# A change to a kernel

A Trainium2 kernel in raw Bass. Each change is traced through the code before it is run; then its result is given, and at the end why.

## The inputs

From the reference program:

~~~python
D_MODEL = 1024
BATCH = 1
SEQ = 512
DEPTH = 2
SB_HEADS = 8
SB_HEAD_DIM = 64
SB_WIDTH = SB_HEADS * SB_HEAD_DIM
DIFF_HEADS = 4
DIFF_QK_DIM = 64
DIFF_V_DIM = 2 * DIFF_QK_DIM
DIFF_QK_WIDTH = DIFF_HEADS * 2 * DIFF_QK_DIM
DIFF_V_WIDTH = DIFF_HEADS * DIFF_V_DIM
ROPE_THETA = 500000.0
ROT_DIM = DIFF_QK_DIM // 4
Q_BLOCK = 128
IN_COLS = 3 * SB_WIDTH + 2 * DIFF_QK_WIDTH + DIFF_V_WIDTH + 2 * D_MODEL
PEER_HEADS = 8
PEER_N_KEYS = 128
PEER_N_EXPERTS = PEER_N_KEYS * PEER_N_KEYS
PEER_TOPK = 16
PEER_QUERY_DIM = 256
PEER_HALF_DIM = PEER_QUERY_DIM // 2
PEER_CHUNK = 128
NORM_EPS = 1e-6
kernel_name = "hybrid_sb_diffattn_peer_adaln"
_drawn_inputs = setup_inputs
def setup_inputs(seed: int = 0) -> dict:
    key = jax.random.key(seed)
    ks = jax.random.split(key, 20)
    f32 = jnp.float32
    D = D_MODEL
    nrm = lambda k, shape, s: jax.random.normal(k, shape, f32) * s
    return {
        "x": nrm(ks[0], (BATCH, SEQ, D), 1.0),
        "c": nrm(ks[1], (BATCH, D), 1.0),
        "norm1_g": 1.0 + nrm(ks[2], (DEPTH, D), 0.02),
        "norm2_g": 1.0 + nrm(ks[3], (DEPTH, D), 0.02),
        "ada_w": nrm(ks[4], (DEPTH, D, 6 * D), 0.5 * D ** -0.5),
        "ada_b": nrm(ks[5], (DEPTH, 6 * D), 0.02),
        "w_in": nrm(ks[6], (DEPTH, D, IN_COLS), D ** -0.5),
        "gate_b": nrm(ks[7], (DEPTH, 2 * D), 0.02),
        "diff_lambda": nrm(ks[8], (DEPTH, 4, DIFF_QK_DIM), 0.1),
        "diff_subln_g": 1.0 + nrm(ks[9], (DEPTH, DIFF_V_DIM), 0.02),
        "w_branch_sb": nrm(ks[10], (DEPTH, SB_WIDTH, D), SB_WIDTH ** -0.5),
        "w_branch_diff": nrm(ks[11], (DEPTH, DIFF_V_WIDTH, D), DIFF_V_WIDTH ** -0.5),
        "w_out": nrm(ks[12], (DEPTH, D, D), D ** -0.5),
        "peer_wq": nrm(ks[13], (DEPTH, D, PEER_HEADS * PEER_QUERY_DIM), D ** -0.5),
        "peer_subkeys": nrm(ks[14], (DEPTH, PEER_HEADS, 2, PEER_N_KEYS, PEER_HALF_DIM), PEER_HALF_DIM ** -0.5),
        "peer_u": nrm(ks[15], (DEPTH, PEER_N_EXPERTS, D), D ** -0.5),
        "peer_v": nrm(ks[16], (DEPTH, PEER_N_EXPERTS, D), 1.0),
        "final_g": 1.0 + nrm(ks[17], (D,), 0.02),
    }
def setup_inputs(seed=0):
    import zlib
    import numpy as np
    out = dict(_drawn_inputs(seed))
    spreads = {}
    factors = {'gate_b': 4.031, 'diff_subln_g': 3.279, 'final_g': 2.872}
    for name, (base, spread) in spreads.items():
        noise = np.random.default_rng([zlib.crc32(name.encode()), seed]).standard_normal(out[name].shape)
        drawn = base * np.exp(spread * noise) if base else spread * noise
        out[name] = __import__('jax').numpy.asarray(drawn.astype(out[name].dtype))
    for name, factor in factors.items():
        out[name] = (out[name] * factor).astype(out[name].dtype)
    return out
~~~

## The kernel

This version passes the check below. Parts that the changes do not touch are left out, as marked.

~~~python
import math
from contextlib import ExitStack
import numpy as np
import concourse.bass as bass
from concourse import mybir
F32 = mybir.dt.float32
U32 = mybir.dt.uint32
ALU = mybir.AluOpType
ACT = mybir.ActivationFunctionType
AX = mybir.AxisListType
P = 128
D = 1024
KD = D // P
SEQ = 512
CH = SEQ // P
DEPTH = 2
HD = 64
TURNS = 4
MT = D // P
N_KEYS = 128
N_EXPERTS = N_KEYS * N_KEYS
HEADS = 8
TOPK = 16
EPS = 1e-6
ROT = 16
ROPE_THETA = 500000.0
SCALE = 1.0 / math.sqrt(HD)
MOD_BLOCKS = 6 * D // 512
FIRST_BLOCKS = 4
TURN_BLOCKS = MOD_BLOCKS // TURNS
GATE1, SHIFT2, GAIN2, GATE2, SHIFT1, GAIN1 = range(6)
RING = 8
GCH = 2
UNITS = HEADS * GCH
ROWS = 2 * TOPK
DT0 = GCH * P
ND = CH - GCH
NT = ND * P
TILES = N_KEYS
HALF = TILES // 2
STREAM = 4
STREAMED = 2 * TILES
BATCH = 8
P_ACT = 6
NB = NT // BATCH
BLOCKS = 4
G_START = 302
LOWEST = -3.0e38
LAM_INIT = [0.8 - 0.6 * math.exp(-0.3 * i) for i in range(DEPTH)]
IDENT, NEG_UPPER, NEG_ONES, STRICT, NEG_MASK, ROPE_PERM = range(6)
N_CONST = 6
Y_BANK = [6, 0, 6, 0]
OUT_BANK = [0, 2, 4, 0]
TR_BANK = [0, 2, 4, 2]
A_WQKV = 0
A_SOFT = 6144
A_W = 7168
A_QKV = 8192
A_L = 12288
A_P = 16384
A_WT = 18432
A_YN = 19456
A_ROPE = 19712
A_YSB = 20736
A_YD = 22784
A_MERGED = 24832
A_SIG = 28928
A_WOUT = 8192
A_MW = 0
A_ADAW = 24832
A_ACC = 28928
A_BIAS = 30464
A_RING = 0
A_QW = 20736
A_QST = 23040
A_OUT_TMP = 24064
A_ACT = 8192
A_SC0 = 24576
A_STREAM = 24832
A_H2 = 28928
A_Q1 = 30976
A_ONEHOT = 32512
A_TOPK = 33024
A_ADAW2 = 32256
ARENA = 34304
def build(nc, io, out):
    with ExitStack() as ctx:
        def sb(name, shape, dt=F32):
            return ctx.enter_context(nc.sbuf_tensor(name, shape, dt))
        def sem(name):
            return ctx.enter_context(nc.semaphore(name))
        ps = ctx.enter_context(nc.psum_tensor("ps", [P, 8, 512], F32))
        x = sb("x_res", [P, CH, D])
        hT = sb("hT", [P, KD, SEQ])
        mod = sb("mod", [P, 6, D])
        g_row = sb("g_row", [P, D])
        h_row = sb("h_row", [P, D])
        const = sb("const", [P, N_CONST, P])
        ones = sb("ones", [P, P])
        cos_t = sb("cos_t", [P, SEQ])
        sin_t = sb("sin_t", [P, SEQ])
        c_raw = sb("c_raw", [P, KD])
        c_sig = sb("c_sig", [P, KD])
        c_act = sb("c_act", [P, KD])
# ... lines 105 to 123 left out
        def part(at, *dims):
            n = int(np.prod(dims))
            v = arena[:, at:at + n]
            if len(dims) == 2:
                v = v.rearrange("p (a b) -> p a b", a=dims[0])
            if len(dims) == 3:
                v = v.rearrange("p (a b c) -> p a b c", a=dims[0], b=dims[1])
            return v
# ... lines 132 to 139 left out
        L = part(A_L, 2, CH, SEQ)
# ... lines 141 to 143 left out
        rope_tmp = part(A_ROPE, 2, SEQ)
# ... lines 145 to 159 left out
        act_t = part(A_ACT, HALF, NT)
        stream = part(A_STREAM, STREAM, D)
        u_turned = mod[:, SHIFT1:GAIN1 + 1, :]
        sc0 = part(A_SC0, 2, N_KEYS)
        h2 = part(A_H2, CH, D)
        p1 = mod[:, SHIFT1:GAIN1 + 1, :]
        q1 = part(A_Q1, 2, BATCH * HALF)
        onehot = part(A_ONEHOT, 2 * TOPK, TOPK)
        gsc = x[:, :, :].rearrange("p c d -> p (c d)").rearrange("p (a b c d) -> p a b c d", a=GCH, b=HEADS, c=2)
        dsc = mod[:, GAIN2, :].rearrange("p (a b c d) -> p a b c d", a=2, b=ND, c=2)
        peer_sum = mod[:, 0:GCH, :]
        pre = g_row[:, 0:ND * 3 * P].rearrange("p (a b c) -> p a b c", a=ND, b=3)
        pqgT = h_row[:, 0:3 * NT].rearrange("p (a b) -> p a b", a=3)
        at = [A_TOPK]
        def small(*dims):
            v = part(at[0], *dims)
            at[0] += int(np.prod(dims))
            assert at[0] <= ARENA
            return v
# ... lines 179 to 202 left out
        iota = sb("iota", [P, P])
        expert0 = sb("expert0", [P, DEPTH])
        x_dram = nc.dram_tensor("x_scratch", (P, CH, D), F32, kind="Internal").ap()
        mod_dram = nc.dram_tensor("mod_scratch", (P, 2, D), F32, kind="Internal").ap()
        S = {n: sem(n) for n in (
            "c_in const_in x_in c_sig_done c_act_done zeros_done layer_done small_in lam_summed lam_exped g_in "
            "norm_gain bias_in mod_mm mod_evac acc_done sq_done sq2_done norm_h tr_done hT_ev "
            "q_ev k_ev v_ev dqraw_ev dkraw_ev dv_mm dv_ev rope_mm dq_ready dk_ready "
            "z_done  ln_done L_done b_done w_exp w_masked pv_done ysb_ev "
            "s_done max_done p_exp dw_done wt_done wt_ev y_done y_sq yn_done yt_done yd_ev "
            "sig_done merged_done wout_in wo_done x_upd "
            "query0_done qst0_ev sc0_done sc0_ev query_done qst_ev sc_done sc_ev topk_done gate_exp dots_done gelu_done "
            "row_used st_used ut_done ut_ev a_used a_ev iota_mm iota_ev td_done exp_t_done pre_done pt_done pq_ev p_done q_done g_done gm_done "
            "x_out x_back out_sq out_ready out_done "
            "parked_act parked_dve parked_pool parked_pe parked_sp").split()}
        ada_in = [sem(f"ada_in{i}") for i in range(3)]
# ... lines 219 to 221 left out
        m_mm = [sem(f"m_mm{i}") for i in range(2)]
        q_in = [sem(f"q_in{i}") for i in range(2)]
        row_in = [sem(f"row_in{i}") for i in range(RING)]
        st_in = [sem(f"st_in{i}") for i in range(STREAM)]
        def C(n):
            return const[:, n, :]
        def qcols(kb):
            return SEQ - P * kb
        block = ctx.enter_context(nc.Block())
        @block.sync
        def _(sp):
            def park():
                sp.sem_inc(S["parked_sp"], 1)
            sp.dma_start(c_raw[:, :], io["c"]).then_inc(S["c_in"], 16)
            def load_constants():
                sp.dma_start(const[:, :, :], io["const"]).then_inc(S["const_in"], 16)
                sp.dma_start(cos_t[:, :], io["cos"]).then_inc(S["const_in"], 16)
                sp.dma_start(sin_t[:, :], io["sin"]).then_inc(S["const_in"], 16)
                sp.dma_start(iota16[:, :], io["iota16"].partition_broadcast(P)).then_inc(S["const_in"], 16)
                sp.dma_start(x[:, :, :], io["x"].rearrange("(c p) d -> p c d", p=P)).then_inc(S["x_in"], 16)
            def load_half(half, slot):
                sp.dma_start(ada_w[slot], io["ada_w"][bass.ds(half, 1)]
                             .rearrange("a p k n -> p (a k) n")).then_inc(ada_in[slot], 16)
# ... lines 245 to 258 left out
            with sp.Fori(0, DEPTH) as l:
# ... lines 260 to 319 left out
                def load_u(tile, slot):
                    sp.dma_start(stream[:, slot, :], io["u"][bass.ds(tile * P, P), :]).then_inc(st_in[slot], 16)
                def load_v(tile, slot):
                    sp.dma_start(stream[:, slot, :], io["v"][bass.ds(tile * P, P), :]).then_inc(st_in[slot], 16)
                def first_u(half):
                    for s in range(STREAM):
                        sp.wait_ge(S["st_used"], TILES * l + HALF * half + s + 1)
                        park()
                        load_u(l * TILES + HALF * half + s, s)
                def more_u(tile0, n):
                    with sp.Fori(0, n // STREAM) as r:
                        for s in range(STREAM):
                            tile = l * TILES + tile0 + STREAM * r + s
                            sp.wait_ge(S["ut_done"], 2 * TILES * l + 2 * (tile0 - STREAM + 1 + s) + 2 * STREAM * r)
                            park()
                            load_u(tile, s)
                def all_v(half):
                    for s in range(STREAM):
                        sp.wait_ge(S["ut_done"], 2 * TILES * l + 2 * (HALF * half + HALF - STREAM + s + 1))
                        park()
                        load_v(l * TILES + HALF * half + s, s)
                    with sp.Fori(1, HALF // STREAM) as r:
                        for s in range(STREAM):
                            tile = l * TILES + HALF * half + STREAM * r + s
                            sp.wait_ge(S["st_used"], tile + 1)
                            park()
                            load_v(tile, s)
# ... lines 347 to 362 left out
                first_u(1)
                more_u(HALF + STREAM, HALF - STREAM)
                all_v(1)
                sp.wait_ge(S["gm_done"], 2 * NB * l + 2 * NB + 2)
                park()
                sp.dma_start(mod[:, SHIFT1:GAIN1 + 1, :], mod_dram[:, :, :]).then_inc(S["x_back"], 16)
                sp.wait_ge(S["topk_done"], UNITS * l + UNITS)
                park()
                sp.dma_start(x[:, :, :], x_dram[:, :, :]).then_inc(S["x_back"], 16)
            sp.wait_ge(S["layer_done"], DEPTH + 1)
            park()
# ... lines 374 to 379 left out
        def _(pe):
            def park():
                pe.sem_inc(S["parked_pe"], 1)
# ... lines 383 to 389 left out
            pe.sem_inc(S["st_used"], STREAM)
            pe.sem_inc(S["a_used"], 2)
            def mod_block(n, slot):
                pe.wait_ge(S["acc_done"], 2 * n + 2)
                pe.wait_ge(S["mod_evac"], n)
                pe.matmul(ps[:, 6, :], ones[:, :], mod_acc[:, slot, :], start=True, stop=True).then_inc(S["mod_mm"], 1)
# ... lines 396 to 447 left out
            def turn_u(l, half, tile):
                n = TILES * l + HALF * half + tile
                slot = tile % STREAM
                pe.wait_ge(st_in[slot], 1024 * l + 512 * half + 16 * (tile // STREAM) + 16)
                for h in range(2):
                    pe.wait_ge(S["ut_ev"], 2 * n + h + 1)
                    for k in range(4):
                        kk = 4 * h + k
                        last = pe.transpose(ps[:, 4 + h, k * P:(k + 1) * P], stream[:, slot, kk * P:(kk + 1) * P], C(IDENT))
                    last.then_inc(S["ut_done"], 1)
            def act_tile(l, half, tile):
                n = TILES * l + HALF * half + tile
                if tile % 2 == 0:
                    pe.wait_ge(S["a_ev"], HALF * l + HALF // 2 * half + tile // 2 + 1)
                pe.wait_ge(S["ut_ev"], 2 * n + 4)
                for k in range(KD):
                    last = pe.matmul(ps[:, 6 + tile // 2 % 2, tile % 2 * NT:(tile % 2 + 1) * NT],
                                     u_turned[:, tile % 2, k * P:(k + 1) * P], hT[:, k, DT0:SEQ],
                                     start=(k == 0), stop=(k == KD - 1))
                last.then_inc(S["a_used"], 1)
            def act_tiles(l, half, first, end):
                for tile in range(first, end):
                    if tile + 1 < HALF:
                        turn_u(l, half, tile + 1)
                    act_tile(l, half, tile)
            def turn_picks(l):
                pe.wait_ge(S["a_ev"], HALF * l + HALF // 2 + 2)
                pe.wait_ge(S["pre_done"], l + 1)
                for c in range(ND):
                    for m in range(3):
                        last = pe.transpose(ps[:, 6 + c, m * P:(m + 1) * P], pre[:, c, m, :], C(IDENT))
                    last.then_inc(S["pt_done"], 1)
            def gate_maps(l, half):
                with pe.Fori(0, NB // 2) as g:
                    for s in range(2):
                        b = 2 * NB * l + NB * half + 2 * g + s
                        pe.wait_ge(S["p_done"], b + 1)
                        pe.wait_ge(S["q_done"], b + 1)
                        pe.wait_ge(S["gm_done"], b + 1)
                        for t in range(BATCH):
                            last = pe.matmul(ps[:, 6 + s, t * HALF:(t + 1) * HALF], p1[:, s, t * P:(t + 1) * P],
                                             q1[:, s, t * HALF:(t + 1) * HALF], start=True, stop=True)
                        last.then_inc(S["g_done"], 1)
            def value_tiles(l, half):
                pe.wait_ge(S["gm_done"], 2 * NB * l + NB * half + NB + 2)
                for e in range(HALF):
                    slot = e % STREAM
                    pe.wait_ge(st_in[slot], 1024 * l + 512 * half + 16 * (e // STREAM) + 272)
                    for c in range(ND):
                        for n in range(2):
                            last = pe.matmul(ps[:, 2 * c + n, :], act_t[:, e, c * P:(c + 1) * P],
                                             stream[:, slot, n * 512:(n + 1) * 512],
                                             start=(half == 0 and e == 0), stop=(half == 1 and e == HALF - 1))
                    last.then_inc(S["st_used"], 1)
# ... lines 502 to 507 left out
            def key_products(i, ks):
                for k in ks:
                    last = pe.matmul(ps[:, 1, :], w_qkv[:, 1, k, :], hT[:, k, :], start=(k == 0), stop=(k == KD - 1))
                return last
# ... lines 512 to 642 left out
            with pe.Fori(0, DEPTH) as l:
# ... lines 644 to 690 left out
                        act_tiles(l, 0, 8 * hd, 8 * hd + 8)
                act_tiles(l, 0, 8 * (HEADS - 2), HALF)
                turn_picks(l)
                gate_maps(l, 0)
                value_tiles(l, 0)
                turn_u(l, 1, 0)
                act_tiles(l, 1, 0, HALF)
                gate_maps(l, 1)
                value_tiles(l, 1)
        @block.scalar
        def _(act):
            def park():
                act.sem_inc(S["parked_act"], 1)
# ... lines 704 to 713 left out
            act.sem_inc(S["a_ev"], 2)
            act.sem_inc(S["ut_ev"], 2)
# ... lines 716 to 722 left out
            def square_sum(ch):
                act.activation(h_row[:, :], x[:, ch, :], ACT.Square, accum_out=ss[:, ch:ch + 1])
                act.drain()
# ... lines 726 to 770 left out
            def act_evac(l, half, pair):
                act.wait_ge(S["a_used"], TILES * l + HALF * half + 2 * pair + 4)
                act.activation(act_t[:, 2 * pair:2 * pair + 2, :].rearrange("p a n -> p (a n)"), ps[:, 6 + pair % 2, :],
                               ACT.Gelu).then_inc(S["a_ev"], 1)
            def gates(l, j):
                act.wait_ge(S["topk_done"], UNITS * l + j + 1)
                act.activation(gexp[:, j % 2, :], best[:, j % 2, :], ACT.Exp, bias=nbest[:, j % 2:j % 2 + 1],
                               accum_out=gsum[:, j % 2:j % 2 + 1]).then_inc(S["gate_exp"], 1)
            def gates_t(l, i):
                act.wait_ge(S["td_done"], HEADS * ND * l + 4 * i + 4)
                act.activation(gexp_t, less_t[:, i % 2, :, :], ACT.Exp).then_inc(S["exp_t_done"], 1)
            def gelu_dots(l, j):
                act.wait_ge(S["dots_done"], UNITS * l + j + 1)
                act.activation(gel[:, j % 2, :], dots[:, j % 2, :], ACT.Gelu).then_inc(S["gelu_done"], 1)
            def picks_out(l):
                for c in range(ND):
                    act.wait_ge(S["pt_done"], ND * l + c + 1)
                    act.copy(pqgT[:, :, c * P:(c + 1) * P],
                             ps[:, 6 + c, 0:3 * P].rearrange("p (a n) -> p a n", a=3)).then_inc(S["pq_ev"], 1)
                act.drain()
            def p_batch(l, half, b):
                s = b % 2
                act.wait_ge(S["g_done"], 2 * NB * l + NB * half + b + G_START - 1)
                park()
                for t in range(P_ACT):
                    n = BATCH * b + t
                    act.activation(p1[:, s, t * P:(t + 1) * P], iota[:, :], ACT.Abs, bias=pqgT[:, 1, n:n + 1], scale=-1.0)
                act.drain()
                act.activation(p1[:, s, 0:P_ACT * P], p1[:, s, 0:P_ACT * P], ACT.Relu, bias=1.0,
                               scale=-1.0).then_inc(S["p_done"], 1)
            def unit_gates(l, j):
                gates(l, j)
                gelu_dots(l, j)
            def u_out(l, half, tile):
                n = TILES * l + HALF * half + tile
                act.wait_ge(S["a_used"], n + 1)
                park()
                for h in range(2):
                    act.wait_ge(S["ut_done"], 2 * n + h + 1)
                    act.copy(u_turned[:, tile % 2, h * 512:(h + 1) * 512], ps[:, 4 + h, :]).then_inc(S["ut_ev"], 1)
            def act_tile(l, half, tile):
                if tile + 1 < HALF:
                    u_out(l, half, tile + 1)
                if tile % 2 == 1:
                    act_evac(l, half, tile // 2)
            def channel_mix(l):
                for hd in range(HEADS):
                    stage_query(l, hd, 0)
                    stage_query(l, hd, 1)
                    stage_scores(l, hd)
                    if hd == 0:
                        u_out(l, 0, 0)
                    if hd % 2 == 0 and hd > 0:
                        gates_t(l, hd // 2 - 1)
                    if hd % 2 == 1:
                        unit_gates(l, hd // 2)
                    if hd < HEADS - 2:
                        for tile in range(8 * hd, 8 * hd + 8):
                            act_tile(l, 0, tile)
                for tile in range(8 * (HEADS - 2), HALF):
                    if tile == HALF - 4:
                        gates_t(l, BLOCKS - 1)
                    act_tile(l, 0, tile)
                picks_out(l)
                for b in range(NB):
                    p_batch(l, 0, b)
                for j in range(4, 7):
                    unit_gates(l, j)
                u_out(l, 1, 0)
                for tile in range(HALF):
                    if tile % 13 == 12 or tile == 2:
                        unit_gates(l, 7 + (tile + 1) // 13)
                    act_tile(l, 1, tile)
                for b in range(NB):
                    p_batch(l, 1, b)
                    if b == 2:
                        unit_gates(l, 12)
                for j in range(13, UNITS):
                    unit_gates(l, j)
            def mix(i, t):
# ... lines 851 to 946 left out
        def _(pool):
            def park():
                pool.sem_inc(S["parked_pool"], 1)
            with pool.Fori(0, DEPTH) as l:
                with pool.Fori(0, TURNS) as t:
                    i = l * TURNS + t
                    for u in range(2 * CH):
                        pool.wait_ge(S["w_exp"], 8 * i + u + 1)
                        park()
                        pool.affine_select(out=w_att[:, u % 2, 0:P], in_=w_att[:, u % 2, 0:P], compare_op=ALU.is_gt,
                                           fill=0.0, base=0, pattern=[[1, P]], channel_multiplier=-1
                                           ).then_inc(S["w_masked"], 1)
                def block(n, table, j):
                    for k in range(TOPK):
                        r = TOPK * n + k
                        pool.wait_ge(S["row_used"], UNITS * ROWS * l + r + 1)
                        park()
                        pool.indirect_dma_start(out=ring[:, r % RING, :], out_offset=None, in_=table,
                                                in_offset=bass.IndirectOffsetOnAxis(ap=idx[:, j % 4, k:k + 1], axis=0)
                                                ).then_inc(row_in[r % RING], 16)
                for j in range(UNITS):
                    pool.wait_ge(S["topk_done"], l * UNITS + j + 1)
                    park()
                    block(max(2 * j - 1, 0), io["u"], j)
                    if j > 0:
                        block(2 * j, io["v"], j - 1)
                block(2 * UNITS - 1, io["v"], UNITS - 1)
        @block.vector
        def _(dve):
            def park():
                dve.sem_inc(S["parked_dve"], 1)
# ... lines 978 to 981 left out
                dve.memset(lam_rest[:, i:i + 1], 1.0 - LAM_INIT[i])
                dve.memset(expert0[:, i:i + 1], float(i * N_EXPERTS))
            for name, n in (("layer_done", 1), ("norm_gain", 1), ("dq_ready", 1), ("dk_ready", 1),
                            ("merged_done", 2), ("row_used", RING), ("gm_done", 2), ("g_done", G_START)):
                dve.sem_inc(S[name], n)
            dve.memset(bias_first, 0.0).then_inc(S["zeros_done"], 1)
            dve.wait_ge(S["c_sig_done"], 1)
# ... lines 989 to 1024 left out
            def rope(i, which, raw, dst, bank, done):
                if which:
                    dve.wait_ge(S["dkraw_ev"], i + 1)
                else:
                    dve.wait_ge(S["dqraw_ev"], i + 1)
                dve.tensor_tensor(rope_tmp[:, 0, :], raw, cos_t[:, :], ALU.mult)
                dve.wait_ge(S["rope_mm"], 2 * i + which + 1)
                dve.tensor_tensor(rope_tmp[:, 1, :], ps[:, bank, :], sin_t[:, :], ALU.mult)
                dve.drain()
                dve.tensor_tensor(dst, rope_tmp[:, 0, :], rope_tmp[:, 1, :], ALU.add).then_inc(S[done], 1)
                dve.drain()
            def mix(i, t):
# ... lines 1037 to 1103 left out
            def top_keys(src):
                top8([s_top[:, c, :] for c in range(2)], [i_top[:, c, :] for c in range(2)],
                     [src[:, c, :] for c in range(2)], [sc_work[:, c, :] for c in range(2)])
# ... lines 1107 to 1113 left out
            def split_picks():
                dve.tensor_scalar(pos_hl[:, 0, :], pos[:, :], 4, None, ALU.logical_shift_right)
                dve.tensor_scalar(pos_hl[:, 1, :], pos[:, :], 15, None, ALU.bitwise_and)
                dve.drain()
# ... lines 1118 to 1133 left out
            def topk(l, j):
                par = j % 2
                top_keys(sc0 if j == 0 else gsc[:, par, j // 2, :, :])
                top_sums(best[:, par, :])
                split_picks()
                read_picks(sel_f)
                pick_rows(l, j)
            def topk_dense(l, head, c):
                dve.wait_ge(S["sc_ev"], 2 * (l * HEADS + head) + 4)
                park()
                top_keys(dsc[:, head % 2, c, :, :])
                top_sums(best_t)
                split_picks()
                read_picks(pre[:, c, 0:2, head * TOPK:(head + 1) * TOPK])
                dve.tensor_scalar(less_t[:, head // 2 % 2, 2 * c + head % 2, :], best_t, best_t[:, 0:1], None,
                                  ALU.subtract).then_inc(S["td_done"], 1)
            def gates_dense(l, i):
                dve.wait_ge(S["exp_t_done"], BLOCKS * l + i + 1)
                park()
                dve.tensor_reduce(gsum_t, gexp_t, AX.X, ALU.add)
                dve.drain()
                dve.reciprocal(rsum_t, gsum_t)
                dve.drain()
                return dve.tensor_tensor(pre[:, :, 2, 2 * i * TOPK:2 * (i + 1) * TOPK].rearrange("p c (h k) -> p c h k", h=2),
                                         gexp_t.rearrange("p (c h) k -> p c h k", c=ND),
                                         rsum_t.rearrange("p (c h) -> p c h", c=ND).unsqueeze(3)
                                         .broadcast_to([P, ND, 2, TOPK]), ALU.mult)
# ... lines 1161 to 1167 left out
            def rows(l, first, end):
                for n in range(first, end):
                    block, k = n // TOPK, n % TOPK
                    row = ring[:, n % RING, :]
                    of_u = block == 0 or block % 2 == 1 and block < 2 * UNITS - 1
                    j = (block + 1) // 2 if of_u else min(block // 2 - 1, UNITS - 1) + block // (2 * UNITS - 1)
                    if k == 0 and not of_u:
                        gate_rows(l, j)
                        if j + 2 < UNITS:
                            topk(l, j + 2)
                    dve.wait_ge(row_in[n % RING], 1024 * l + 16 * (n // RING) + 16)
                    if of_u:
                        dve.tensor_tensor_reduce(row, row, h2[:, j % 2, :], 1.0, 0.0, ALU.mult, ALU.add,
                                                 dots[:, j % 2, k:k + 1]).then_inc(S["row_used"], 1)
                        if k == TOPK - 1:
                            dve.drain().then_inc(S["dots_done"], 1)
                    else:
                        total = peer_sum[:, j % 2, :]
                        dve.scalar_tensor_tensor(total, row, coef[:, k:k + 1], total,
                                                 ALU.mult, ALU.add).then_inc(S["row_used"], 1)
                        dve.drain()
            def q_batch(l, half, b):
                s, of = b % 2, slice(BATCH * b, BATCH * (b + 1))
                dve.wait_ge(S["g_done"], 2 * NB * l + NB * half + b + G_START - 1)
                park()
                n = BATCH - P_ACT
                dve.tensor_tensor(p1[:, s, P_ACT * P:BATCH * P].rearrange("p (t i) -> p t i", t=n),
                                  iota[:, :].unsqueeze(1).broadcast_to([P, n, P]),
                                  pqgT[:, 1, BATCH * b + P_ACT:BATCH * (b + 1)].unsqueeze(2).broadcast_to([P, n, P]),
                                  ALU.is_equal)
                q = q1[:, s, :].rearrange("p (t i) -> p t i", t=BATCH)
                dve.tensor_tensor(q, iota[:, half * HALF:(half + 1) * HALF].unsqueeze(1).broadcast_to([P, BATCH, HALF]),
                                  pqgT[:, 0, of].unsqueeze(2).broadcast_to([P, BATCH, HALF]), ALU.is_equal)
                dve.drain()
                dve.tensor_tensor(q, q, pqgT[:, 2, of].unsqueeze(2).broadcast_to([P, BATCH, HALF]),
                                  ALU.mult).then_inc(S["q_done"], 1)
            def gate_batch(l, half, b):
                dve.wait_ge(S["g_done"], 2 * NB * l + NB * half + b + G_START + 1)
                park()
                acts = act_t[:, :, BATCH * b:BATCH * (b + 1)]
                dve.tensor_tensor(acts, acts, ps[:, 6 + b % 2, 0:BATCH * HALF].rearrange("p (t i) -> p i t", t=BATCH),
                                  ALU.mult).then_inc(S["gm_done"], 1)
            def gate_maps(l, half, block):
                for b in range(NB):
                    q_batch(l, half, b)
                    if b >= 1:
                        gate_batch(l, half, b - 1)
                    if b % 2 == 1:
                        n = TOPK * block + b // 2
                        rows(l, n, n + 1)
                gate_batch(l, half, NB - 1)
            def channel_mix(l):
                dve.wait_ge(S["tr_done"], 4 * CH * l + 4 * CH)
                park()
                for hd in range(HEADS):
                    rows(l, 16 * hd, 16 * hd + 8)
                    topk_dense(l, hd, 0)
                    rows(l, 16 * hd + 8, 16 * hd + 16)
                    topk_dense(l, hd, 1)
                    if hd == 0:
                        topk(l, 1)
                    if hd % 2 == 0 and hd > 0:
                        gates_dense(l, hd // 2 - 1)
                gates_dense(l, BLOCKS - 1).then_inc(S["pre_done"], 1)
                dve.wait_ge(S["pq_ev"], ND * l + ND)
                park()
                gate_maps(l, 0, 8)
                rows(l, 16 * 9, 16 * 25)
                dve.wait_ge(S["a_ev"], HALF * l + HALF + 2)
                park()
                gate_maps(l, 1, 25)
                rows(l, 16 * 26, 16 * 32)
            def add_to_x(l):
                dve.wait_ge(S["x_back"], 32 * l + 32)
                park()
                for c in range(GCH):
                    dve.tensor_tensor(peer_sum[:, c, :], peer_sum[:, c, :], mod[:, GATE2, :], ALU.mult)
                dve.wait_ge(S["st_used"], TILES * l + TILES + STREAM)
                park()
                for c in range(ND):
                    dve.tensor_tensor(h2[:, c, :], ps[:, 2 * c:2 * c + 2, :].rearrange("p a n -> p (a n)"),
                                      mod[:, GATE2, :], ALU.mult)
                dve.drain()
                for c in range(GCH):
                    dve.tensor_tensor(x[:, c, :], x[:, c, :], peer_sum[:, c, :], ALU.add)
                for c in range(ND):
                    dve.tensor_tensor(x[:, GCH + c, :], x[:, GCH + c, :], h2[:, c, :], ALU.add)
# ... lines 1255 to 1330 left out
    half = ROT // 2
# ... lines 1332 to 1336 left out
    cos_t, sin_t = np.ones((P, SEQ), np.float32), np.zeros((P, SEQ), np.float32)
# ... lines 1338 to 1341 left out
def lay_out(a):
    L = DEPTH
# ... lines 1344 to 1369 left out
def kernel(**inputs):
# ... lines 1371 to 1375 left out
    arrays, io = {}, {}
    for name, a in laid.items():
        a = np.ascontiguousarray(a)
        arrays[f"in_{name}_dram"] = a
        io[name] = nc.dram_tensor(f"in_{name}_dram", a.shape, mybir.dt.from_np(a.dtype), kind="ExternalInput").ap()
    out = nc.dram_tensor("out_dram", (1, SEQ, D), F32, kind="ExternalOutput").ap()
# ... lines 1382 to 1385 left out
~~~

## The check

Each version is built for the chip and then run in the instruction-level simulator with its race detector on. The run must end, and the outputs must be finite and agree with the reference within bounds. A version can fail by a data race, a semaphore race, a deadlock, NaN or inf, wrong values, a read of memory that it has not written, or a refusal by the build. The simulator fills memory that was never written with NaN and refuses most reads of bytes that still belong to an earlier tile.

## Change 1, to the kernel above

~~~diff
--- before.py
+++ after.py
@@ -45,6 +45,10 @@
 NB = NT // BATCH
 BLOCKS = 4
 G_START = 302
+G_BANK = [6, 4]
+KEPT = 4
+KEEP0 = 16 * 23
+KEEP1 = 16 * 27
 LOWEST = -3.0e38
 LAM_INIT = [0.8 - 0.6 * math.exp(-0.3 * i) for i in range(DEPTH)]
 IDENT, NEG_UPPER, NEG_ONES, STRICT, NEG_MASK, ROPE_PERM = range(6)
@@ -97,8 +101,8 @@
         h_row = sb("h_row", [P, D])
         const = sb("const", [P, N_CONST, P])
         ones = sb("ones", [P, P])
-        cos_t = sb("cos_t", [P, SEQ])
-        sin_t = sb("sin_t", [P, SEQ])
+        cs = sb("cos_sin", [P, 2, SEQ])
+        cos_t, sin_t = cs[:, 0, :], cs[:, 1, :]
         c_raw = sb("c_raw", [P, KD])
         c_sig = sb("c_sig", [P, KD])
         c_act = sb("c_act", [P, KD])
@@ -163,13 +167,14 @@
         sc0 = part(A_SC0, 2, N_KEYS)
         h2 = part(A_H2, CH, D)
         p1 = mod[:, SHIFT1:GAIN1 + 1, :]
-        q1 = part(A_Q1, 2, BATCH * HALF)
+        q1 = [cs[:, :, :].rearrange("p a n -> p (a n)"), part(A_Q1, D)]
+        kept = [hT[:, 2 * s:2 * s + 2, 0:NT] for s in range(KEPT)]
         onehot = part(A_ONEHOT, 2 * TOPK, TOPK)
         gsc = x[:, :, :].rearrange("p c d -> p (c d)").rearrange("p (a b c d) -> p a b c d", a=GCH, b=HEADS, c=2)
         dsc = mod[:, GAIN2, :].rearrange("p (a b c d) -> p a b c d", a=2, b=ND, c=2)
         peer_sum = mod[:, 0:GCH, :]
         pre = g_row[:, 0:ND * 3 * P].rearrange("p (a b c) -> p a b c", a=ND, b=3)
-        pqgT = h_row[:, 0:3 * NT].rearrange("p (a b) -> p a b", a=3)
+        pqgT = h_row[:, :].rearrange("p (a b) -> p a b", a=4)
         at = [A_TOPK]
         def small(*dims):
             v = part(at[0], *dims)
@@ -203,6 +208,7 @@
         iota = sb("iota", [P, P])
         expert0 = sb("expert0", [P, DEPTH])
         x_dram = nc.dram_tensor("x_scratch", (P, CH, D), F32, kind="Internal").ap()
+        gate_dram = nc.dram_tensor("gate_scratch", (P, NB, BATCH * HALF), F32, kind="Internal").ap()
         mod_dram = nc.dram_tensor("mod_scratch", (P, 2, D), F32, kind="Internal").ap()
         S = {n: sem(n) for n in (
             "c_in const_in x_in c_sig_done c_act_done zeros_done layer_done small_in lam_summed lam_exped g_in "
@@ -212,7 +218,7 @@
             "s_done max_done p_exp dw_done wt_done wt_ev y_done y_sq yn_done yt_done yd_ev "
             "sig_done merged_done wout_in wo_done x_upd "
             "query0_done qst0_ev sc0_done sc0_ev query_done qst_ev sc_done sc_ev topk_done gate_exp dots_done gelu_done "
-            "row_used st_used ut_done ut_ev a_used a_ev iota_mm iota_ev td_done exp_t_done pre_done pt_done pq_ev p_done q_done g_done gm_done "
+            "row_used st_used ut_done ut_ev a_used a_ev iota_mm iota_ev td_done exp_t_done pre_done pt_done pq_ev p_done q_done g_done gm_done gs_done kept_used "
             "x_out x_back out_sq out_ready out_done "
             "parked_act parked_dve parked_pool parked_pe parked_sp").split()}
         ada_in = [sem(f"ada_in{i}") for i in range(3)]
@@ -222,6 +228,8 @@
         m_mm = [sem(f"m_mm{i}") for i in range(2)]
         q_in = [sem(f"q_in{i}") for i in range(2)]
         row_in = [sem(f"row_in{i}") for i in range(RING)]
+        kept_out = [sem(f"kept_out{i}") for i in range(KEPT)]
+        kept_in = [sem(f"kept_in{i}") for i in range(KEPT)]
         st_in = [sem(f"st_in{i}") for i in range(STREAM)]
         def C(n):
             return const[:, n, :]
@@ -235,8 +243,8 @@
             sp.dma_start(c_raw[:, :], io["c"]).then_inc(S["c_in"], 16)
             def load_constants():
                 sp.dma_start(const[:, :, :], io["const"]).then_inc(S["const_in"], 16)
-                sp.dma_start(cos_t[:, :], io["cos"]).then_inc(S["const_in"], 16)
-                sp.dma_start(sin_t[:, :], io["sin"]).then_inc(S["const_in"], 16)
+                sp.dma_start(cos_t, io["cos"]).then_inc(S["const_in"], 16)
+                sp.dma_start(sin_t, io["sin"]).then_inc(S["const_in"], 16)
                 sp.dma_start(iota16[:, :], io["iota16"].partition_broadcast(P)).then_inc(S["const_in"], 16)
                 sp.dma_start(x[:, :, :], io["x"].rearrange("(c p) d -> p c d", p=P)).then_inc(S["x_in"], 16)
             def load_half(half, slot):
@@ -338,6 +346,13 @@
                         sp.wait_ge(S["ut_done"], 2 * TILES * l + 2 * (HALF * half + HALF - STREAM + s + 1))
                         park()
                         load_v(l * TILES + HALF * half + s, s)
+                    if half == 0:
+                        with sp.Fori(0, NB // KEPT) as r:
+                            for s in range(KEPT):
+                                sp.wait_ge(S["gs_done"], NB * l + KEPT * r + s + 3)
+                                park()
+                                sp.dma_start(gate_dram[:, bass.ds(KEPT * r + s, 1), :]
+                                             .rearrange("p a (b n) -> p (a b) n", b=2), kept[s]).then_inc(kept_out[s], 16)
                     with sp.Fori(1, HALF // STREAM) as r:
                         for s in range(STREAM):
                             tile = l * TILES + HALF * half + STREAM * r + s
@@ -363,9 +378,11 @@
                 first_u(1)
                 more_u(HALF + STREAM, HALF - STREAM)
                 all_v(1)
-                sp.wait_ge(S["gm_done"], 2 * NB * l + 2 * NB + 2)
+                sp.wait_ge(S["a_used"], TILES * l + TILES + 2)
                 park()
                 sp.dma_start(mod[:, SHIFT1:GAIN1 + 1, :], mod_dram[:, :, :]).then_inc(S["x_back"], 16)
+                sp.dma_start(cos_t, io["cos"]).then_inc(S["x_back"], 16)
+                sp.dma_start(sin_t, io["sin"]).then_inc(S["x_back"], 16)
                 sp.wait_ge(S["topk_done"], UNITS * l + UNITS)
                 park()
                 sp.dma_start(x[:, :, :], x_dram[:, :, :]).then_inc(S["x_back"], 16)
@@ -477,20 +494,25 @@
                     for m in range(3):
                         last = pe.transpose(ps[:, 6 + c, m * P:(m + 1) * P], pre[:, c, m, :], C(IDENT))
                     last.then_inc(S["pt_done"], 1)
-            def gate_maps(l, half):
+            def gate_maps(l):
                 with pe.Fori(0, NB // 2) as g:
                     for s in range(2):
-                        b = 2 * NB * l + NB * half + 2 * g + s
+                        b = NB * l + 2 * g + s
                         pe.wait_ge(S["p_done"], b + 1)
                         pe.wait_ge(S["q_done"], b + 1)
                         pe.wait_ge(S["gm_done"], b + 1)
+                        pe.wait_ge(S["gs_done"], b + 1)
                         for t in range(BATCH):
-                            last = pe.matmul(ps[:, 6 + s, t * HALF:(t + 1) * HALF], p1[:, s, t * P:(t + 1) * P],
-                                             q1[:, s, t * HALF:(t + 1) * HALF], start=True, stop=True)
+                            last = pe.matmul(ps[:, G_BANK[s] + t // 4, t % 4 * P:(t % 4 + 1) * P],
+                                             p1[:, s, t * P:(t + 1) * P], q1[s][:, t * P:(t + 1) * P], start=True, stop=True)
                         last.then_inc(S["g_done"], 1)
             def value_tiles(l, half):
-                pe.wait_ge(S["gm_done"], 2 * NB * l + NB * half + NB + 2)
+                if half == 0:
+                    pe.wait_ge(S["gm_done"], NB * l + NB + 2)
+                    pe.wait_ge(S["gs_done"], NB * l + NB + 2)
                 for e in range(HALF):
+                    if half == 1 and e % (HALF // 2) == 0:
+                        pe.wait_ge(S["kept_used"], 2 * NB * l + NB * (e // (HALF // 2)) + NB + KEPT)
                     slot = e % STREAM
                     pe.wait_ge(st_in[slot], 1024 * l + 512 * half + 16 * (e // STREAM) + 272)
                     for c in range(ND):
@@ -691,11 +713,10 @@
                         act_tiles(l, 0, 8 * hd, 8 * hd + 8)
                 act_tiles(l, 0, 8 * (HEADS - 2), HALF)
                 turn_picks(l)
-                gate_maps(l, 0)
+                gate_maps(l)
                 value_tiles(l, 0)
                 turn_u(l, 1, 0)
                 act_tiles(l, 1, 0, HALF)
-                gate_maps(l, 1)
                 value_tiles(l, 1)
         @block.scalar
         def _(act):
@@ -784,20 +805,34 @@
                 act.activation(gel[:, j % 2, :], dots[:, j % 2, :], ACT.Gelu).then_inc(S["gelu_done"], 1)
             def picks_out(l):
                 for c in range(ND):
+                    of = slice(c * P, (c + 1) * P)
                     act.wait_ge(S["pt_done"], ND * l + c + 1)
-                    act.copy(pqgT[:, :, c * P:(c + 1) * P],
-                             ps[:, 6 + c, 0:3 * P].rearrange("p (a n) -> p a n", a=3)).then_inc(S["pq_ev"], 1)
+                    act.copy(pqgT[:, 0:3, of], ps[:, 6 + c, 0:3 * P].rearrange("p (a n) -> p a n", a=3)).then_inc(S["pq_ev"], 1)
+                    act.mul(pqgT[:, 3, of], ps[:, 6 + c, 2 * P:3 * P], -1.0)
                 act.drain()
-            def p_batch(l, half, b):
+            def p_batch(l, b):
                 s = b % 2
-                act.wait_ge(S["g_done"], 2 * NB * l + NB * half + b + G_START - 1)
+                act.wait_ge(S["g_done"], NB * l + b + G_START - 1)
                 park()
                 for t in range(P_ACT):
                     n = BATCH * b + t
                     act.activation(p1[:, s, t * P:(t + 1) * P], iota[:, :], ACT.Abs, bias=pqgT[:, 1, n:n + 1], scale=-1.0)
                 act.drain()
-                act.activation(p1[:, s, 0:P_ACT * P], p1[:, s, 0:P_ACT * P], ACT.Relu, bias=1.0,
-                               scale=-1.0).then_inc(S["p_done"], 1)
+                for t in range(P_ACT):
+                    n = BATCH * b + t
+                    last = act.activation(p1[:, s, t * P:(t + 1) * P], p1[:, s, t * P:(t + 1) * P], ACT.Relu,
+                                          bias=pqgT[:, 2, n:n + 1], scale=pqgT[:, 3, n:n + 1])
+                last.then_inc(S["p_done"], 1)
+            def keep_batch(l, b):
+                bank, slot = G_BANK[b % 2], b % KEPT
+                act.wait_ge(S["g_done"], NB * l + b + G_START + 1)
+                park()
+                if b >= KEPT:
+                    act.wait_ge(kept_out[slot], 16 * (NB // KEPT) * l + 16 * (b // KEPT))
+                    park()
+                act.copy(kept[slot].rearrange("p a (t i) -> p a t i", t=4),
+                         ps[:, bank:bank + 2, :].rearrange("p a (t i) -> p a t i", t=4)[:, :, :, HALF:2 * HALF]
+                         ).then_inc(S["gs_done"], 1)
             def unit_gates(l, j):
                 gates(l, j)
                 gelu_dots(l, j)
@@ -822,8 +857,8 @@
                         u_out(l, 0, 0)
                     if hd % 2 == 0 and hd > 0:
                         gates_t(l, hd // 2 - 1)
-                    if hd % 2 == 1:
-                        unit_gates(l, hd // 2)
+                    if hd in (1, 2, 4, 5, 7):
+                        unit_gates(l, (1, 2, 4, 5, 7).index(hd))
                     if hd < HEADS - 2:
                         for tile in range(8 * hd, 8 * hd + 8):
                             act_tile(l, 0, tile)
@@ -833,18 +868,19 @@
                     act_tile(l, 0, tile)
                 picks_out(l)
                 for b in range(NB):
-                    p_batch(l, 0, b)
-                for j in range(4, 7):
+                    p_batch(l, b)
+                    if b >= 1:
+                        keep_batch(l, b - 1)
+                    if b == 16:
+                        unit_gates(l, 5)
+                keep_batch(l, NB - 1)
+                for j in range(6, 9):
                     unit_gates(l, j)
                 u_out(l, 1, 0)
                 for tile in range(HALF):
-                    if tile % 13 == 12 or tile == 2:
-                        unit_gates(l, 7 + (tile + 1) // 13)
+                    if tile in (4, 19, 33, 48):
+                        unit_gates(l, 9 + (4, 19, 33, 48).index(tile))
                     act_tile(l, 1, tile)
-                for b in range(NB):
-                    p_batch(l, 1, b)
-                    if b == 2:
-                        unit_gates(l, 12)
                 for j in range(13, UNITS):
                     unit_gates(l, j)
             def mix(i, t):
@@ -956,9 +992,21 @@
                         pool.affine_select(out=w_att[:, u % 2, 0:P], in_=w_att[:, u % 2, 0:P], compare_op=ALU.is_gt,
                                            fill=0.0, base=0, pattern=[[1, P]], channel_multiplier=-1
                                            ).then_inc(S["w_masked"], 1)
+                def read_kept(r, half):
+                    slot = r % KEPT
+                    pool.wait_ge(S["kept_used"], 2 * NB * l + NB * half + r + 1)
+                    park()
+                    if half == 0 and r < KEPT:
+                        pool.wait_ge(kept_out[slot], 16 * (NB // KEPT) * l + 16 * (NB // KEPT))
+                        park()
+                    pool.dma_start(kept[slot], gate_dram[:, r, :].rearrange("p (a n) -> p a n", a=2)).then_inc(kept_in[slot], 16)
                 def block(n, table, j):
                     for k in range(TOPK):
                         r = TOPK * n + k
+                        if r in range(KEEP0, KEEP0 + NB):
+                            read_kept(r - KEEP0, 0)
+                        if r in range(KEEP1, KEEP1 + NB):
+                            read_kept(r - KEEP1, 1)
                         pool.wait_ge(S["row_used"], UNITS * ROWS * l + r + 1)
                         park()
                         pool.indirect_dma_start(out=ring[:, r % RING, :], out_offset=None, in_=table,
@@ -982,7 +1030,7 @@
                 dve.memset(lam_rest[:, i:i + 1], 1.0 - LAM_INIT[i])
                 dve.memset(expert0[:, i:i + 1], float(i * N_EXPERTS))
             for name, n in (("layer_done", 1), ("norm_gain", 1), ("dq_ready", 1), ("dk_ready", 1),
-                            ("merged_done", 2), ("row_used", RING), ("gm_done", 2), ("g_done", G_START)):
+                            ("merged_done", 2), ("row_used", RING), ("gm_done", 2), ("gs_done", 2), ("kept_used", KEPT), ("g_done", G_START)):
                 dve.sem_inc(S[name], n)
             dve.memset(bias_first, 0.0).then_inc(S["zeros_done"], 1)
             dve.wait_ge(S["c_sig_done"], 1)
@@ -1027,9 +1075,9 @@
                     dve.wait_ge(S["dkraw_ev"], i + 1)
                 else:
                     dve.wait_ge(S["dqraw_ev"], i + 1)
-                dve.tensor_tensor(rope_tmp[:, 0, :], raw, cos_t[:, :], ALU.mult)
+                dve.tensor_tensor(rope_tmp[:, 0, :], raw, cos_t, ALU.mult)
                 dve.wait_ge(S["rope_mm"], 2 * i + which + 1)
-                dve.tensor_tensor(rope_tmp[:, 1, :], ps[:, bank, :], sin_t[:, :], ALU.mult)
+                dve.tensor_tensor(rope_tmp[:, 1, :], ps[:, bank, :], sin_t, ALU.mult)
                 dve.drain()
                 dve.tensor_tensor(dst, rope_tmp[:, 0, :], rope_tmp[:, 1, :], ALU.add).then_inc(S[done], 1)
                 dve.drain()
@@ -1186,59 +1234,70 @@
                         dve.scalar_tensor_tensor(total, row, coef[:, k:k + 1], total,
                                                  ALU.mult, ALU.add).then_inc(S["row_used"], 1)
                         dve.drain()
-            def q_batch(l, half, b):
-                s, of = b % 2, slice(BATCH * b, BATCH * (b + 1))
-                dve.wait_ge(S["g_done"], 2 * NB * l + NB * half + b + G_START - 1)
-                park()
-                n = BATCH - P_ACT
-                dve.tensor_tensor(p1[:, s, P_ACT * P:BATCH * P].rearrange("p (t i) -> p t i", t=n),
-                                  iota[:, :].unsqueeze(1).broadcast_to([P, n, P]),
-                                  pqgT[:, 1, BATCH * b + P_ACT:BATCH * (b + 1)].unsqueeze(2).broadcast_to([P, n, P]),
-                                  ALU.is_equal)
-                q = q1[:, s, :].rearrange("p (t i) -> p t i", t=BATCH)
-                dve.tensor_tensor(q, iota[:, half * HALF:(half + 1) * HALF].unsqueeze(1).broadcast_to([P, BATCH, HALF]),
-                                  pqgT[:, 0, of].unsqueeze(2).broadcast_to([P, BATCH, HALF]), ALU.is_equal)
-                dve.drain()
-                dve.tensor_tensor(q, q, pqgT[:, 2, of].unsqueeze(2).broadcast_to([P, BATCH, HALF]),
+            def q_batch(l, b):
+                s, n = b % 2, BATCH - P_ACT
+                of, rest = slice(BATCH * b, BATCH * (b + 1)), slice(BATCH * b + P_ACT, BATCH * (b + 1))
+                dve.wait_ge(S["g_done"], NB * l + b + G_START - 1)
+                park()
+                p = p1[:, s, P_ACT * P:BATCH * P].rearrange("p (t i) -> p t i", t=n)
+                dve.tensor_tensor(p, iota[:, :].unsqueeze(1).broadcast_to([P, n, P]),
+                                  pqgT[:, 1, rest].unsqueeze(2).broadcast_to([P, n, P]), ALU.is_equal)
+                dve.tensor_tensor(q1[s].rearrange("p (t i) -> p t i", t=BATCH),
+                                  iota[:, :].unsqueeze(1).broadcast_to([P, BATCH, P]),
+                                  pqgT[:, 0, of].unsqueeze(2).broadcast_to([P, BATCH, P]), ALU.is_equal)
+                dve.drain()
+                dve.tensor_tensor(p, p, pqgT[:, 2, rest].unsqueeze(2).broadcast_to([P, n, P]),
                                   ALU.mult).then_inc(S["q_done"], 1)
-            def gate_batch(l, half, b):
-                dve.wait_ge(S["g_done"], 2 * NB * l + NB * half + b + G_START + 1)
+            def gate_batch(l, b):
+                bank = G_BANK[b % 2]
+                dve.wait_ge(S["g_done"], NB * l + b + G_START + 1)
                 park()
                 acts = act_t[:, :, BATCH * b:BATCH * (b + 1)]
-                dve.tensor_tensor(acts, acts, ps[:, 6 + b % 2, 0:BATCH * HALF].rearrange("p (t i) -> p i t", t=BATCH),
-                                  ALU.mult).then_inc(S["gm_done"], 1)
-            def gate_maps(l, half, block):
+                gate = ps[:, bank:bank + 2, :].rearrange("p a (t i) -> p (a t) i", t=4)[:, :, 0:HALF]
+                dve.tensor_tensor(acts, acts, gate.rearrange("p t i -> p i t"), ALU.mult).then_inc(S["gm_done"], 1)
+            def gate_maps(l, row0):
                 for b in range(NB):
-                    q_batch(l, half, b)
+                    q_batch(l, b)
                     if b >= 1:
-                        gate_batch(l, half, b - 1)
-                    if b % 2 == 1:
-                        n = TOPK * block + b // 2
-                        rows(l, n, n + 1)
-                gate_batch(l, half, NB - 1)
+                        gate_batch(l, b - 1)
+                    rows(l, row0 + b, row0 + b + 1)
+                gate_batch(l, NB - 1)
+            def kept_batch(l, part, r):
+                slot = r % KEPT
+                dve.wait_ge(kept_in[slot], 32 * (NB // KEPT) * l + 16 * (NB // KEPT) * part + 16 * (r // KEPT) + 16)
+                acts = act_t[:, 32 * part:32 * part + 32, BATCH * r:BATCH * (r + 1)].rearrange("p e (a t) -> p e a t", a=2)
+                gate = kept[slot].rearrange("p a (t i) -> p i a t", t=4)[:, 32 * part:32 * part + 32]
+                dve.tensor_tensor(acts, acts, gate, ALU.mult).then_inc(S["kept_used"], 1)
+            def kept_maps(l, part, row0):
+                dve.wait_ge(S["a_ev"], HALF * l + HALF // 2 + HALF // 4 * (part + 1) + 2)
+                park()
+                for r in range(NB):
+                    kept_batch(l, part, r)
+                    rows(l, row0 + r, row0 + r + 1)
             def channel_mix(l):
                 dve.wait_ge(S["tr_done"], 4 * CH * l + 4 * CH)
                 park()
                 for hd in range(HEADS):
-                    rows(l, 16 * hd, 16 * hd + 8)
+                    rows(l, 20 * hd, 20 * hd + 10)
                     topk_dense(l, hd, 0)
-                    rows(l, 16 * hd + 8, 16 * hd + 16)
-                    topk_dense(l, hd, 1)
                     if hd == 0:
                         topk(l, 1)
+                    rows(l, 20 * hd + 10, 20 * hd + 20)
+                    topk_dense(l, hd, 1)
                     if hd % 2 == 0 and hd > 0:
                         gates_dense(l, hd // 2 - 1)
                 gates_dense(l, BLOCKS - 1).then_inc(S["pre_done"], 1)
+                rows(l, 160, 164)
                 dve.wait_ge(S["pq_ev"], ND * l + ND)
                 park()
-                gate_maps(l, 0, 8)
-                rows(l, 16 * 9, 16 * 25)
-                dve.wait_ge(S["a_ev"], HALF * l + HALF + 2)
-                park()
-                gate_maps(l, 1, 25)
-                rows(l, 16 * 26, 16 * 32)
+                gate_maps(l, 164)
+                rows(l, 196, KEEP0)
+                kept_maps(l, 0, KEEP0)
+                rows(l, KEEP0 + NB, KEEP1)
+                kept_maps(l, 1, KEEP1)
+                rows(l, KEEP1 + NB, UNITS * ROWS)
             def add_to_x(l):
-                dve.wait_ge(S["x_back"], 32 * l + 32)
+                dve.wait_ge(S["x_back"], 64 * l + 64)
                 park()
                 for c in range(GCH):
                     dve.tensor_tensor(peer_sum[:, c, :], peer_sum[:, c, :], mod[:, GATE2, :], ALU.mult)
~~~

### Trace

1. Hunks in order.
- Constants: G_BANK [6,4], KEPT 4, KEEP0 368, KEEP1 432.
- cos and sin become two rows of `cs` [P,2,512].
- `q1` becomes [cs, arena 30976..32000]. `kept[s]` is hT rows 2s and 2s+1, columns 0:256. `pqgT` grows to four rows of h_row.
- New gate_dram, `gs_done`, `kept_used`, `kept_out[4]`, `kept_in[4]`.
- SP: 32 stores of kept slots. The mod reload waits on `a_used`. cos and sin are reloaded on `x_back`.
- PE: one gate pass of [128,128] products into banks 6,7 or 4,5. `value_tiles` waits change.
- ACT: the gate folds into Relu, `keep_batch` is new, and `unit_gates` move.
- Pool: `read_kept`. DVE: `q_batch`, `gate_batch`, `kept_maps`, a new row schedule, and `x_back` 64.

2. Space and shapes. `cs` takes the bytes of the two old tables. pqgT is 4*256 = 1024, all of h_row. q1[1] ends at 32000, below A_ONEHOT 32512. A kept slot is 2*256 = 512 = 8 tokens * 64 keys, as is one gate_dram row.

3. Gate values. ACT computes Relu(-g*|i-key|+g). Distance 0 gives g; distance 1 gives 0; farther is negative and clipped, since g is a softmax weight. Row 3 of pqgT is written by `act.mul(pqgT[:, 3, of], ...)` and read only by ACT after the `act.drain()` closing `picks_out`. DVE's two tokens per batch multiply by row 2 after a drain. Each product lands at column t%4*128 of bank t//4; columns 0:64 are half 0 and 64:128 half 1, as both readers slice.

4. Gate-loop semaphores. g_done starts at 302. p_batch 0 waits 301, batch 1 waits 302, batch 2 waits 303, met by product 0; batch 31 waits 332, product 29. Buffers alternate by two, so this closes. PE batch 2 needs gm_done 3 and gs_done 3, both started at 2: both readers have left banks 6,7. Layer 1 adds 32 everywhere.

5. Do banks 4,5 collide with the transposes? Half 0's last turned tile precedes `act_tiles` on PE and is consumed through `ut_ev`. Before `turn_u(l, 1, 0)`, `value_tiles` waits gm_done and gs_done NB*l+34, so both readers of all 32 batches are done.

6. Two readers of one bank. `gate_batch` (DVE) and `keep_batch` (ACT) both wait g_done NB*l+b+303, then read the same bank pair, disjoint columns. Nothing orders one after the other. The Trainium skill's PSUM page says ScalarE and VectorE reads of one bank and quadrant at the same time raise PSUM_COLLISION on silicon, disjoint columns included. No byte is written by either read, so it is no ordinary memory race; whether the simulator's detector models read against read at bank level is not settled by any line. This stays open as the main risk.

7. hT as kept storage. Query matmuls read columns 0:256 before `gate_maps` in PE order, and the skill says matmuls complete in order; keep_batch follows g_done. Act tiles read only DT0:SEQ = 256:512, disjoint. keep_batch 4 waits kept_out[0] at 128l+16, the first store. SP store 0 waits gs_done 32l+3, that copy.

8. Read-back. Pool waits kept_out[slot] at 128l+128 for r = 0..3, all eight stores of that slot. Later r uses the same slot, so its DRAM row is covered. r = 4 waits kept_used 64l+5, which is kept batch 0 done from the start of 4. For half 1, r = 0 needs 64l+33, batch 29-1 = index 28 done, the last use of slot 0. kept_in for part 1, r = 31 is 256l+128+112+16 = 256l+256, the sixteenth load.

9. Pool against DVE deadlock. Row 368+r needs row 360+r used and kept batch r-4 done. DVE does kept batch r-4 after row 368+r-5, issued earlier. No cycle.

10. SP placement. The stores come after four v loads and before the fifth. PE's first value tile waits for gs_done, which needs kept_out from these stores; the SP reaches them once `ut_done` counts half 0's last tiles. No cycle.

11. act_t. kept_maps part 0 waits a_ev 64l+32+16+2: pairs 0..15, tiles 0..31. Part 1 waits all 32 pairs. PE e=0 waits kept_used 64l+36 and e=32 waits 64l+68. These match 32 and 64 batches plus 4.

12. Row schedule against ACT. topk(m) sits at row 32(m-1): topk(2) at row 32 comes after `topk_dense(l,1,0)`; topk(3) at 64 falls in hd 3 and needs head 1; topk(5) at 128 needs head 2. topk(1) now precedes row 16. unit_gates(j) needs dots at row 32j-1, or row 15 for j=0: j=0 at hd 1, j=1 (row 31) at hd 2, j=2 (63) at hd 4, j=3 (95) at hd 5, j=4 (127) at hd 7; every row is in an hd already scored. gates_t at hd 6 needs rows below 120, thus gate 2 at row 96, done at hd 4. Tile HALF-4 needs row 128's gate 3, done.

13. Later units. gate 5 at row 192 (DVE b=28) comes from ACT b=16, whose dots ended at row 159. Units 6..8 need rows to 255. Unit 12 at tile 48 needs row 383 inside kept_maps 0, whose a_ev closes at tile 31. Unit 13 needs row 415 and gate 11, done at tile 33. Unit 15 needs row 479. No cycle.

14. Reloads. `a_used` 128l+130 means every half-1 act matmul has finished, so mod rows are free; cs was last read by gate products earlier on PE. Four DMAs give 64, and DVE waits 64l+64 before the next rope. `stage_query` and `stage_scores` are not fully printed.

15. Operands. The new patterns have at most three free dimensions, as `gates_dense` has. GpSimd touches only SBUF and DRAM. Pointer scale and bias on ACT are legal by the ScalarE page.

16. Weighing. All counts, slots and cycles traced close. The riskiest new memory reuse is kept in hT, closed by the kept_out and kept_used waits. The unordered ACT and DVE reads of one bank pair could be reported as a bank conflict. A pass is the likelier forecast.

Verdict before the run: it passes the check (chance of passing: 63 in 100).

### Result

The version failed with a data race.

~~~text
PsumBankConflict: PSUM bank conflict (core 0): DVE READ(ps) and the earlier Activation READ(ps) both use PSUM bank 6, partitions 0-31, and nothing orders them: the earlier instruction is Activation instruction #576 and engine DVE is only synchronized with Activation instructions through #563.
Prior Instruction I-9455 : ACT TensorCopy out=[dt.float32@hT_set:[[4096, 128], [512, 2], [1, 256]]] in=[dt.float32@ps_set+3136:[[4096, 128], [128, 8], [1, 64]]]  update:S[gs_done]++1
Current Instruction I-17418 : DVE TensorTensor out=[dt.float32@arena_set+8192:[[34304, 128], [256, 64], [1, 8]]] in=[dt.float32@arena_set+8192:[[34304, 128], [256, 64], [1, 8]], dt.float32@ps_set+3072:[[4096, 128], [1, 64], [128, 8]]] op=AluOpType.mult  update:S[gm_done]++1
~~~

## Trying a fix

Step 6 found this fault: the Activation read is `keep_batch` updating `gs_done`, and the DVE read is `gate_batch` updating `gm_done`. Both start in bank 6, at 3136 and 3072. Both wait only for `g_done`; DVE is synchronized through #563, not #576. The repair tried here makes one reader wait for the other.

~~~diff
--- before.py
+++ after.py
@@ -1252,4 +1252,5 @@
                 bank = G_BANK[b % 2]
                 dve.wait_ge(S["g_done"], NB * l + b + G_START + 1)
+                dve.wait_ge(S["gs_done"], NB * l + b + 3)
                 park()
                 acts = act_t[:, :, BATCH * b:BATCH * (b + 1)]
~~~

`gs_done` starts at 2, so NB * l + b + 3 is reached exactly when `keep_batch` b has read its banks. The next product there already waits for `gm_done`. `keep_batch` b waits for product b and an older store, never for `gate_batch` b, so no printed cycle appears. What remains is a fault the first one hid, chiefly in the reuse of hT; that lowers the chance moderately. Chance of passing: 77 in 100.

The patched version passed the check.

The pass confirms that with `gate_batch` held for `gs_done` NB * l + b + 3 no bank conflict or other fault remains in the check; the patched version was not run on a chip. "Both wait only for `g_done`" holds for batches 0 to 3, but from b = KEPT on `keep_batch` also waits for `kept_out`. The patch cures the fault. It gives up the overlap of the two reads of one bank pair.

## Why change 1 failed

The rule that decides the case is per bank and quadrant: two engines may not use the same quadrant of one PSUM bank unordered, reads against reads and disjoint columns included. The message reports a breach of it, and the Trainium skill's PSUM page measured ScalarE-read with VectorE-read collisions on trn2, with error 1004 and mostly wrong data. A chip would be harmed whenever the reads overlap. Before the change only DVE read the gate products.

The trace in hindsight. Step 6 had the cause: it named the pair, the shared wait and the disjoint columns, and cited the page. It then went wrong by treating the matter as open: "whether the simulator's detector models read against read at bank level is not settled by any line". The check fails a version on a data race, and the page says reads against reads in one bank and quadrant collide, so an unordered pair in one bank was enough to forecast a failure. Its remark that no byte is written is true of the bank but has no bearing under that rule.

The question to ask was only whether some wait orders `keep_batch` against `gate_batch` for the same b. Step 6 had answered it: "Nothing orders one after the other". Step 16 named the conflict again as something that could be reported, and still forecast a pass. Step 5 misplaces one call: half 0's last `turn_u` runs inside `act_tiles`, not before it. It still comes before `gate_maps` on PE, and the last `act_tile` waits for its `ut_ev`, so the conclusion there holds. The semaphore counts in steps 4, 7, 8 and 11 and the row counts in step 13 stand on recount, and the patched version passes with them unchanged.

To carry over. When a change adds a second engine that reads or writes a PSUM bank in a quadrant that another engine uses, look for a wait that orders the two accesses; a shared producer semaphore does not order them, and disjoint columns do not make them safe.
